# A change to a kernel

A Trainium2 kernel in Tile. Each change is traced through the code before it is run; then its result is given, and at the end why.

## The inputs

From the reference program:

~~~python
D_MODEL = 1024
BATCH = 1
SEQ = 1024
DEPTH = 1
GRID_W = 64
CTX_LEN = 256
D_SSM = D_MODEL // 2
SSM_GROUP_CH = 16
SSM_GROUPS = D_SSM // SSM_GROUP_CH
SSM_STATE = 64
D_POOL = D_MODEL // 2
POOL_WINDOWS = (2, 4, 8, 16)
POOL_GROUP_CH = D_POOL // len(POOL_WINDOWS)
FFN_HIDDEN = ((8 * D_MODEL // 3 + 255) // 256) * 256
RMS_EPS = 1e-6
DT_MIN = 1e-3
DT_MAX = 1e-1
kernel_name = "hybrid_s5_pool_prefix_dit_block"
_drawn_inputs = setup_inputs
def setup_inputs(seed: int = 0) -> dict:
    key = jax.random.key(seed)
    ks = jax.random.split(key, 28)
    f32 = jnp.float32
    def nrm(k, shape, scale):
        return jax.random.normal(k, shape, f32) * scale
    G, P, CH = SSM_GROUPS, SSM_STATE, SSM_GROUP_CH
    n_idx = jnp.arange(P, dtype=f32)
    return {
        "x": nrm(ks[0], (BATCH, SEQ, D_MODEL), 1.0),
        "c": nrm(ks[1], (BATCH, D_MODEL), 1.0),
        "ctx": nrm(ks[2], (BATCH, CTX_LEN, D_MODEL), 1.0),
        "c_ctx": nrm(ks[3], (D_MODEL,), 1.0),
        "w_mod": nrm(ks[4], (DEPTH, D_MODEL, 6 * D_MODEL), 0.5 * D_MODEL ** -0.5),
        "b_mod": nrm(ks[5], (DEPTH, 6 * D_MODEL), 0.01),
        "norm1_g": 1.0 + nrm(ks[6], (DEPTH, D_MODEL), 0.05),
        "norm2_g": 1.0 + nrm(ks[7], (DEPTH, D_MODEL), 0.05),
        "w_in": nrm(ks[8], (DEPTH, D_MODEL, D_SSM + D_POOL + 2 * D_MODEL), D_MODEL ** -0.5),
        "s5_a_re": -0.5 + nrm(ks[9], (DEPTH, 2, G, P), 0.01),
        "s5_a_im": math.pi * n_idx + nrm(ks[10], (DEPTH, 2, G, P), 0.01),
        "s5_log_dt": jax.random.uniform(ks[11], (DEPTH, 2, G), f32, math.log(DT_MIN), math.log(DT_MAX)),
        "s5_b_re": nrm(ks[12], (DEPTH, 2, G, P, CH), (2 * CH) ** -0.5),
        "s5_b_im": nrm(ks[13], (DEPTH, 2, G, P, CH), (2 * CH) ** -0.5),
        "s5_c_re": nrm(ks[14], (DEPTH, 2, G, CH, P), (2 * P) ** -0.5),
        "s5_c_im": nrm(ks[15], (DEPTH, 2, G, CH, P), (2 * P) ** -0.5),
        "s5_d": nrm(ks[16], (DEPTH, D_SSM), 0.5),
        "w_glu": nrm(ks[17], (DEPTH, D_SSM, D_SSM), D_SSM ** -0.5),
        "b_glu": nrm(ks[18], (DEPTH, D_SSM), 0.01),
        "pool_w": nrm(ks[19], (DEPTH, len(POOL_WINDOWS), POOL_GROUP_CH, POOL_GROUP_CH), POOL_GROUP_CH ** -0.5),
        "pool_scale": 1.0 + nrm(ks[20], (DEPTH, D_POOL), 0.1),
        "w_branch_a": nrm(ks[21], (DEPTH, D_SSM, D_MODEL), D_SSM ** -0.5),
        "w_branch_b": nrm(ks[22], (DEPTH, D_POOL, D_MODEL), D_POOL ** -0.5),
        "w_out": nrm(ks[23], (DEPTH, D_MODEL, D_MODEL), D_MODEL ** -0.5),
        "w_ffn_in": nrm(ks[24], (DEPTH, D_MODEL, 2 * FFN_HIDDEN), D_MODEL ** -0.5),
        "w_ffn_out": nrm(ks[25], (DEPTH, FFN_HIDDEN, D_MODEL), FFN_HIDDEN ** -0.5),
        "final_norm_g": 1.0 + nrm(ks[26], (D_MODEL,), 0.05),
    }
def setup_inputs(seed=0):
    import zlib
    import numpy as np
    out = dict(_drawn_inputs(seed))
    spreads = {}
    factors = {'ctx': 64.0,
     'c_ctx': 64.0,
     'b_mod': 5.765,
     'norm1_g': 6.41,
     'norm2_g': 3.575,
     's5_a_re': 64.0,
     's5_a_im': 64.0,
     's5_log_dt': 64.0,
     's5_b_re': 64.0,
     's5_b_im': 64.0,
     's5_c_re': 64.0,
     's5_c_im': 64.0,
     'w_glu': 8.0,
     'b_glu': 64.0,
     'pool_scale': 3.741}
    for name, (base, spread) in spreads.items():
        noise = np.random.default_rng([zlib.crc32(name.encode()), seed]).standard_normal(out[name].shape)
        drawn = base * np.exp(spread * noise) if base else spread * noise
        out[name] = __import__('jax').numpy.asarray(drawn.astype(out[name].dtype))
    for name, factor in factors.items():
        out[name] = (out[name] * factor).astype(out[name].dtype)
    return out
~~~

## The kernel

This version passes the check below. Parts that the changes do not touch are left out, as marked.

~~~python
import math
from collections import deque
from contextlib import ExitStack
import numpy as np
import concourse.bass as bass
import concourse.tile as tile
from concourse import mybir
from concourse.masks import make_identity
F32 = mybir.dt.float32
F32R = mybir.dt.float32r
I32 = mybir.dt.int32
AF = mybir.ActivationFunctionType
OP = mybir.AluOpType
D = 1024
# ... lines 15 to 19 left out
def half_pi_parts():
    parts, rest = [], math.pi / 2
    for _ in range(4):
# ... lines 23 to 34 left out
class Weights:
# ... lines 36 to 75 left out
    def take(self, ahead=1):
# ... lines 77 to 79 left out
        for _ in range(ahead - len(self.ready)):
            self.prep()
        return w
class Kernel:
# ... lines 84 to 90 left out
    def pool(self, name, side="left", bufs=1, space=None):
        kw = {"space": space} if space is not None else {"side": side, "reuse_waits": "tile"}
        return self.tc.tile_pool(name=name, bufs=bufs, **kw)
    def tmp(self):
        return self.const.tile([128, 512], F32, name="tmp", bufs=3)
    def raw(self):
        return self.wp.tile([128, 2048], F32, name="raw", bufs=2)
    def wt(self):
        return self.wp.tile([128, 1024], F32R, name="wt", bufs=5)
    def psum(self):
        return self.ps.tile([128, 512], F32, name="ps")
# ... lines 102 to 109 left out
    def rstd(self, pool, ss, n, tag, bufs=1):
        nc = self.nc
        new = lambda x: pool.tile([128, n], F32, name=tag + x, bufs=bufs)
        v, w, y, t = new("v"), new("w"), new("y"), new("t")
        nc.vector.tensor_scalar(v, ss, 1.0 / D, EPS, op0=OP.mult, op1=OP.add)
        nc.vector.tensor_scalar(w, ss, -0.5 / D, -0.5 * EPS, op0=OP.mult, op1=OP.add)
        nc.vector.tensor_scalar(y.bitcast(I32), v.bitcast(I32), -0.5, 1597463007.0,
                                op0=OP.mult, op1=OP.add)
        for _ in range(3):
# ... lines 119 to 125 left out
    def drain(self, n=None):
        while self.queue and (n is None or n > 0):
            self.queue.popleft()()
            if n is not None:
                n -= 1
    def run(self):
        tc, nc, es = self.tc, self.nc, self.es
        self.const = es.enter_context(self.pool("const"))
        self.wp = es.enter_context(self.pool("weights"))
        self.ps = es.enter_context(self.pool("ps", bufs=8, space=bass.MemoryType.PSUM))
        self.dram = es.enter_context(self.pool("scratch", space=bass.MemoryType.DRAM))
        es.enter_context(tc.manual_schedule())
# ... lines 138 to 148 left out
        hs, par, bpar = ExitStack(), ExitStack(), ExitStack()
        self.par = par.enter_context(self.pool("par", side="right"))
        self.bpar = bpar.enter_context(self.pool("bpar", side="right"))
        self.startup(hs)
        self.input_proj()
        bpar.close()
        vs = ExitStack()
        self.vp = vs.enter_context(self.pool("v"))
        self.sp = vs.enter_context(self.pool("span"))
# ... lines 158 to 162 left out
        self.section = {}
        eps = ExitStack()
        self.chunk_states(eps)
        for d in range(2):
            if f"W{d}" in self.dbg_outs:
                nc.sync.dma_start(self.dbg_outs[f"W{d}"][:, (1-d)*640:(9-d)*640], self.V[d][:, 1-d:9-d].rearrange("p a g b -> p (a g b)"))
        side = self.scan_steps()
        self.gate("b", 1, 2, side)
        self.flush_sections()
        eps.close()
        self.gate("b", 2, 8, side)
        with self.pool("fpool", side="right") as fp:
            loads = [self.f_loads(fp, m) for m in range(2)]
            self.gate("a", 0, 1, side)
            self.gate("a", 1, 2, side, 2)
            for _ in side:
                pass
            for d in range(2):
                if f"V{d}" in self.dbg_outs:
                    for i in range(9):
                        nc.sync.dma_start(self.dbg_outs[f"V{d}"][:, i * 512:i * 512 + 512].rearrange("p (g b) -> p g b", b=16), self.V[d][:, i, :, 0:16])
            for m in range(4):
                self.f_phase(fp, m, loads)
                if m == 1:
                    self.gate("a", 2, 3)
            if "yT" in self.dbg_outs:
                for m in range(4):
                    nc.sync.dma_start(self.dbg_outs["yT"][m * 128:m * 128 + 128], self.yT[m].rearrange("p t n -> p (t n)"))
        par.close()
        vs.close()
        self.ap1 = es.enter_context(self.pool("acts1", side="right"))
        self.bp = es.enter_context(self.pool("bpool", side="right"))
        self.late_gates()
        hs.close()
        self.ap2 = es.enter_context(self.pool("acts2"))
        self.rp = es.enter_context(self.pool("rowsp"))
        merged = self.branches()
        self.ffn(*self.out_proj(merged))
    def weight_order(self):
        W = self.W8 = Weights(self)
        cols = lambda w, c, n: w[:, c:c + n].rearrange("(k p) m -> p k m", p=128)
        two = [(0, 0), (0, 128)]
        w_in = self.w_in[0]
        W.units += W.job([cols(w_in, 896, 128)], 8, 128, [(0, 0)])
        for c in list(range(0, 512, 256)) + list(range(2048, 3072, 256)) + list(range(1024, 2048, 256)):
            W.units += W.job([cols(w_in, c, 256)], 8, 256, two)
            if c == 1280:
                W.units += W.job([self.pool_w[0].rearrange("j c m -> c j m")], 4, 128, [(0, 0)])
        W.units += W.job([cols(self.w_glu[0], 0, 512)], 4, 512, [(0, i * 128) for i in range(4)])
        for c in range(0, D, 256):
            W.units += W.job([cols(w[0], c, 256) for w in (self.w_branch_b, self.w_branch_a)], 4, 256,
                             [(s, i) for i in (0, 128) for s in (0, 1)])
        for b in range(NB):
            g = W.job([cols(self.w_ffn_in[0], b * 256, 256)], 8, 256, two)
            u = W.job([cols(self.w_ffn_in[0], FFN + b * 256, 256)], 8, 256, two)
            W.units += [g[0], u[0], g[1], u[1]]
    def load_small(self, sp, i):
        nc = self.nc
        srcs = (((self.c[0], 8), (self.c_ctx, 8)),
                ((self.b_mod[0], 48), (self.norm1_g[0], 8)),
                ((self.norm2_g[0], 8), (self.pool_scale[0], 4), (self.b_glu[0], 4)))[i]
        self.rows[i] = sp.tile([sum(n for _, n in srcs), 128], F32, name=f"rows{i}")
        at = 0
        for src, n in srcs:
            nc.sync.dma_start(self.rows[i][at:at + n, :], src.rearrange("(k p) -> k p", p=128))
            at += n
        if i == 2:
            self.drow = sp.tile([8, 4, 32], F32, name="drow")
            nc.vector.memset(self.drow, 0.0)
            nc.sync.dma_start(self.drow[:, :, 0:16], self.s5_d[0].rearrange("(u g c) -> u g c", g=4, c=16))
    def constants(self):
        nc, const = self.nc, self.const
        self.ident = const.tile([128, 128], F32, name="ident")
        make_identity(nc, self.ident)
        self.ones = const.tile([128, 128], F32, name="ones")
        nc.vector.memset(self.ones, 1.0)
        self.sgn = const.tile([128, 1], F32, name="sgn")
        nc.vector.memset(self.sgn[0:64], -1.0)
        nc.vector.memset(self.sgn[64:128], 1.0)
        self.nsgn = const.tile([128, 1], F32, name="nsgn")
# ... lines 243 to 252 stand in the diff
        nc, rows = self.nc, self.rows[i]
        n, at = rows.shape[0], (0, 16, 72)[i]
        p = self.psum()
        nc.tensor.transpose(p[:, :n], rows, self.ident[:n, :n])
        if i == 0:
            nc.scalar.activation(self.cols[:, :n], p[:, :n], AF.Silu)
        else:
            nc.vector.tensor_copy(self.cols[:, at:at + n], p[:, :n])
        if i == 1:
            nc.vector.tensor_scalar(self.cols[:, 24:32], self.cols[:, 24:32], 1.0, None, op0=OP.add)
        if i == 2:
# ... lines 264 to 271 stand in the diff
        nc.gpsimd.iota(pos, pattern=[[1, 64]], base=0, channel_multiplier=0,
                       allow_small_or_imprecise_dtypes=True)
        self.inv = const.tile([128, 4, 64], F32, name="inv")
        lo = sp.tile([128, 64], F32, name="plo")
        for j, w in enumerate(WINDOWS):
            o = self.inv[:, j]
            nc.vector.tensor_scalar(lo, pos, float(-(w // 2)), 0.0, op0=OP.add, op1=OP.max)
            nc.vector.tensor_scalar(o, pos, float(w // 2), 64.0, op0=OP.add, op1=OP.min)
            nc.vector.tensor_tensor(o, o, lo, op=OP.subtract)
            nc.vector.reciprocal(o, o)
    def modulate(self, p, w, m, z, dst):
        nc = self.nc
        tmp = self.tmp()
        nc.scalar.activation(tmp[:, :w], p[:, :w], AF.Identity, scale=m[:, 2 + z:3 + z], bias=m[:, z:z + 1])
        nc.vector.tensor_copy(dst[0], tmp[:, :w])
# ... lines 287 to 311 stand in the diff
            nc.sync.dma_start(w, self.w_in[0, k * 128:k * 128 + 128, 512:896])
            slab_raw[k] = w
        def split_slab(k):
            t = self.wt()
            hi, lo = t[:, 0:384], t[:, 384:768]
            nc.scalar.activation(hi, slab_raw[k], AF.Copy)
            (nc.vector if k < 4 else nc.gpsimd).tensor_tensor(lo, slab_raw[k], hi.bitcast(F32), op=OP.subtract)
# ... lines 319 to 326 stand in the diff
                nc.vector.tensor_scalar(x3[:, t0 + i], x3[:, t0 + i], r[:, i:i + 1], None, op0=OP.mult)
# ... lines 328 to 356 stand in the diff
            wh, wl = slabs[kt]
            a = tuple(x[:, kt, q * 512:q * 512 + 512] for x in self.h)
# ... lines 359 to 468 stand in the diff
        self.s5_trans_b("c", 1)
        self.W8.load()
        for n in ("Pr", "Pi"):
            self.dbg(n, getattr(self, n).rearrange("p a b -> p (a b)"))
        self.W8.prep()
        st.close()
        self.mm_ub = mm
    def load_ctx(self):
        nc = self.nc
        self.xc = self.raw().rearrange("p (t d) -> p t d", t=2)
        for t in range(8):
            src = bass.AP(tensor=self.ctx.tensor, offset=self.ctx.offset + t * D,
                          ap=[[8 * D, 8], [64 * D, 4], [1, D]])
            nc.sync.dma_start(self.xc[(t % 4) * 32:(t % 4) * 32 + 32, t // 4], src)
    def scale_ctx(self, sp):
        nc = self.nc
        ss = sp.tile([128, 2, 2], F32, name="css")
        for t in range(2):
            for q in range(2):
                nc.scalar.activation(self.tmp(), self.xc[:, t, q * 512:q * 512 + 512], AF.Square,
                                     accum_out=ss[:, q, t:t + 1])
        nc.vector.tensor_tensor(ss[:, 0], ss[:, 0], ss[:, 1], op=OP.add)
        r = self.rstd(sp, ss[:, 0], 2, "rc")
        for t in range(2):
            nc.vector.tensor_scalar(self.xc[:, t], self.xc[:, t], r[:, t:t + 1], None, op0=OP.mult)
    def input_proj(self):
        nc = self.nc
        st = ExitStack()
        sp = st.enter_context(self.pool("inproj", side="right"))
        new_ut = lambda: sp.tile([128, 8, 160], F32, name="ut")
        ut = new_ut()
        hc = [sp.tile([128, 8, 256], F32R, name=f"hc{i}") for i in range(2)]
        pools = [self.pool_diff(sp, j) for j in range(4)]
        def begin(j, ps):
            next(pools[j])
            pools[j].send(ps)
        def chain(*gens):
            for g in gens:
                yield from g
        mats = chain(self.build_e(sp), self.build_f(sp))
        def pool_steps():
            for j in range(4):
                next(pools[j])
                yield
                if 1 <= j <= 2:
                    begin(j + 1, self.ub[j + 1])
                yield from pools[j]
        pooling = pool_steps()
        for q in range(2):
            self.mm_ub(6, q)
        for kt in range(8):
            if kt == 2:
                self.mm_ub(7, 0)
            if kt == 5:
                self.mm_ub(7, 1)
                begin(0, self.ub[0])
                begin(1, self.ub[1])
            p = self.psum()
            for t in range(2):
                nc.tensor.transpose(p[:, t * 128:t * 128 + 128], self.xc[:, t, kt * 128:kt * 128 + 128], self.ident)
            self.modulate(p, 256, self.mods[:, kt], 1, [b[:, kt] for b in hc])
            if kt >= 5:
                next(pooling, None)
        self.W8.load()
        def side():
            i = 0
            while True:
                next(mats, None)
                if i % 2:
                    next(pooling, None)
                i += 1
                yield
        side = side()
        self.ub.append(self.proj(None, side))
        for m in range(4):
            ps = self.proj(hc, side)
            ut = ut if m == 0 else new_ut()
            for q in range(2):
                nc.scalar.activation(ut[:, 4 - 4 * q:8 - 4 * q, 0:128][:, ::-1],
                                     ps[q].rearrange("p (t n) -> p t n", t=4), AF.Copy)
            nc.scalar.activation(ut[:, :, 128:160][:, ::-1], ps[2][:, :256].rearrange("p (t n) -> p t n", t=8), AF.Copy)
            nc.scalar.dma_start(self.uT[m], ut)
        for g in (mats, pooling):
            for _ in g:
                pass
        st.close()
    def proj(self, hc=None, side=None, ahead=1):
        wh, wl = self.W8.take(ahead)
        ps = [self.psum() for _ in range(3 if hc else 2)]
# ... lines 558 to 566 left out
    def pool_diff(self, ep, j):
# ... lines 568 to 571 left out
        up = ep.tile([128, 80, 16], F32, name="up", bufs=2)
# ... lines 573 to 579 left out
        while True:
            a, b = (1, 0) if width == 2 else (width // 4, width // 4)
            s = ep.tile([128, 80, 16], F32, name="s", bufs=3)
# ... lines 583 to 592 left out
        dn = ep.tile([128, 80, 16], F32, name="s", bufs=3)[:, 0:64].rearrange("p (t i) b -> p t i b", t=8)
# ... lines 594 to 606 left out
    def s5_trans_a(self):
        nc, par = self.nc, self.bpar
        p = self.psum()
        for i in range(3):
            nc.tensor.transpose(p[:, i * 64:i * 64 + 64], self.nat[:, i].rearrange("q s p -> q (s p)"),
                                self.ident[:64, :64])
# ... lines 613 to 629 left out
    def s5_trans_b(self, kind, hf):
        nc = self.nc
        own, exc = (self.own_exc[kind][:, i, :, hf * 8:hf * 8 + 8] for i in range(2))
        p = self.psum()
        for c in range(8):
            nc.tensor.transpose(p[:, c * 64:c * 64 + 64], self.nats[kind][hf * 8 + c], self.ident[:64, :64])
        v = p.rearrange("p (c q) -> p q c", c=8)
        if kind == "c":
            nc.scalar.activation(own, v, AF.Copy, scale=self.nsgn)
        else:
            nc.scalar.activation(own, v, AF.Copy)
        nc.scalar.activation(exc[0:64], v[64:128], AF.Copy)
        nc.scalar.activation(exc[64:128], v[0:64], AF.Copy)
# ... lines 643 to 653 left out
    def s5_discretize_a(self):
        N = 64
        par = self.bpar
# ... lines 657 to 789 left out
    def build_e(self, sp):
        nc = self.nc
        sh = [128, 4, 16, 8]
        before = None
        for i in range(17):
# ... lines 795 to 806 left out
            if before:
                e, dst = before
                p = self.psum()
                for g in range(4):
                    nc.tensor.transpose(p[:, g * 128:g * 128 + 128], e[:, g].rearrange("p c t -> p (c t)"), self.ident)
                et = sp.tile([128, 512], F32, name="out", bufs=2)
# ... lines 813 to 817 left out
    def ef_tiles(self, sp):
        return sp.tile([128, 576], F32, name="ef", bufs=4), sp.tile([128, 576], F32, name="eft", bufs=2)
    def build_f(self, sp):
        nc = self.nc
        sh = [128, 4, 9, 16]
        before, ends = None, None
        kb = {}
        bb = self.own_exc["b"].rearrange("p a q c -> p (a q c)")
        def end(u, p):
# ... lines 827 to 829 left out
            nc.vector.scalar_tensor_tensor(o, self.eyes, self.dcol[:, u:u + 1], o, op0=OP.mult, op1=OP.add)
            src = bass.AP(tensor=b.tensor, offset=b.offset, ap=[b.ap[0], [16, 8], [1, 128]])
            nc.sync.dma_start(self.Md[u // 2][:, :, u % 2], src)
        for i in range(18):
            u, d = i // 2, 1 - i % 2
            if i < 16:
                if d == 1:
                    kb[u] = sp.tile([128, 240], F32, name="kb", bufs=2)
# ... lines 838 to 850 left out
            if before:
# ... lines 852 to 855 left out
                p = self.psum()
                for g in range(4):
                    at = (bd * 32 + bu * 4 + g) * 16
                    nc.tensor.matmul(p[32 * g:32 * g + 32, 0:128], bb[:, at:at + 32],
                                     f[:, g, bd:bd + 8].rearrange("p s c -> p (s c)"),
                                     start=True, stop=True, skip_group_check=True)
# ... lines 862 to 868 left out
    def chunk_states(self, es):
        nc, vp = self.nc, self.vp
        self.V = V = [vp.tile([128, 9, 32, 20], F32, name=f"V{d}") for d in range(2)]
        ep = es.enter_context(self.pool("epool", side="right"))
        U, ET = {}, {}
        def load_u(m, q=nc.sync):
            U[m] = ep.tile([128, 8, 160], F32, name="U", bufs=3)
            q.dma_start(U[m], self.uT[m].rearrange("(g c) t n -> (c t) g n", g=8))
        def load_e(m, d, q=nc.sync):
            ET[m, d] = ep.tile([128, 8, 128], F32, name="ET", bufs=4)
# ... lines 879 to 885 left out
        sections = self.mod_sections((2,), self.work.rearrange("p a n -> p (a n)"),
                                     ep.tile([128, 2, 512], F32, name="eacc"))
        self.s5_powers()
        self.gate("b", 0, 1)
        for m in range(4):
            for d in range(2):
                for g0, n in ((0, 3), (3, 3), (6, 2)):
                    p = self.psum()
                    for i in range(n):
                        nc.tensor.matmul(p[:, i * 160:i * 160 + 160], ET[m, d][:, g0 + i], U[m][:, g0 + i],
                                         start=True, stop=True, skip_group_check=True)
# ... lines 897 to 907 left out
    def scan_steps(self):
        nc, sp, V = self.nc, self.sp, self.V
# ... lines 910 to 937 left out
        X = work[:, 0:4].rearrange("p (z i) (s q) -> p z (i s) q", z=2, q=64)
        tot = [V[0][:, 8], V[1][:, 0]]
        for lo, first, n in ((16, 0, 4), (0, 4, 15)):
            for d in range(2):
                src = tot[d][:, :, lo:lo + n] if d == 0 or n == 4 else tot[d][:, :, 1:16]
                x = X[:, 0, first:first + n, d * 32:d * 32 + 32].rearrange("p b g -> p g b")
                C.tensor_copy(x if d == 0 else x[:, :, ::-1], src)
            A.activation(X[0:64, 1, first:first + n], X[64:128, 0, first:first + n], AF.Copy)
            A.activation(X[64:128, 1, first:first + n], X[0:64, 0, first:first + n], AF.Copy)
# ... lines 947 to 949 left out
        for k in range(18):
            C.tensor_tensor(b, X[:, ::-1, k], self.AI[:, ::-8], op=OP.mult)
            C.tensor_tensor(a, X[:, :, k], ar, op=OP.mult)
            C.tensor_tensor(X[:, :, k + 1], X[:, :, k + 1], b, op=OP.add)
            C.tensor_tensor(X[:, :, k + 1], X[:, :, k + 1], a, op=OP.add)
# ... lines 955 to 957 left out
        for d in range(2):
            x, xs = (X[:, z, 3:19, d * 32:d * 32 + 32].rearrange("p b g -> p g b") for z in range(2))
# ... lines 960 to 974 left out
    def f_loads(self, fp, m):
        nc = self.nc
        Fw = fp.tile([128, 2, 8, 128], F32, name="Fw", bufs=2)
        nc.sync.dma_start(Fw, self.Fd[m])
        M = fp.tile([128, 4, 2, 128], F32, name="M", bufs=2)
        nc.sync.dma_start(M, self.Md[m].rearrange("(g c) t u n -> c t g u n", g=4)[0:16].rearrange(
            "c t g u n -> (c t) g (u n)").rearrange("p g (u n) -> p g u n", u=2))
        U = fp.tile([128, 8, 128], F32, name="U2", bufs=2)
        nc.sync.dma_start(U, self.uT[m].rearrange("(g c) t n -> (c t) g n", g=8)[:, :, 0:128])
        return Fw, M, U
    def f_phase(self, fp, m, loads):
# ... lines 986 to 988 left out
        for hf in range(2):
            p = self.psum()
            for i in range(4):
                g = hf * 4 + i
                o = p[:, i * 128:i * 128 + 128]
                nc.tensor.matmul(o, M[:, i, hf], U[:, g], start=True, stop=False, skip_group_check=True)
                for d in range(2):
                    nc.tensor.matmul(o, Fw[:, d, g], self.V[d][:, d:d + 8, m * 8 + g, 0:16],
                                     start=False, stop=(d == 1), skip_group_check=True)
# ... lines 998 to 1002 left out
    def at1(self, dt=F32R):
        return self.ap1.tile([128, 512], dt, name="a1", bufs=36)
    def at2(self, dt=F32R):
        return self.ap2.tile([128, 512], dt, name="a2", bufs=32)
    def ld(self, src=None):
        t = self.bp.tile([128, 512], F32, name="ld", bufs=7)
# ... lines 1009 to 1019 left out
    def mod_sections(self, todo, work=None, sums=None):
# ... lines 1021 to 1023 left out
        def load(i):
            if i < n:
                h, k = divmod(i, 8)
                c = todo[h // 2] * D + h % 2 * 512
                w[i] = self.ld() if work is None else work[:, i % 6 * 512:i % 6 * 512 + 512]
                nc.sync.dma_start(w[i], self.w_mod[0, k * 128:k * 128 + 128, c:c + 512])
        def finish(h):
            s, q = todo[h // 2], h % 2
            if q == 0:
                self.section[s] = self.const.tile([128, 8], F32, name=f"cols{s}")
            cols = self.section[s]
            p, a = self.psum(), acc.pop(h)[0]
            for j in range(4):
                nc.tensor.matmul(p[:, j:j + 1], a[:, j * 128:j * 128 + 128], self.ones[:, 0:1],
                                 start=(j == 0), stop=True, skip_group_check=True)
            b = 16 + s * 8 + q * 4
            nc.vector.tensor_tensor(cols[:, 4 * q:4 * q + 4], p[:, :4], self.cols[:, b:b + 4], op=OP.add)
            if q == 1 and s in (2, 5):
                nc.sync.dma_start(self.gd[s // 3].rearrange("(k p) -> p k", p=128), cols)
            if q == 1 and s == 4:
                nc.vector.tensor_scalar(cols, cols, 1.0, None, op0=OP.add)
                nc.vector.tensor_tensor(cols, cols, self.cols[:, 72:80], op=OP.mult)
        def flush(age=0):
            for h in [h for h, (_, i) in acc.items() if i is not None and at[0] - i >= age]:
                finish(h)
        self.flush_sections = flush
        def steps():
            for i in range(ahead):
                load(i)
            for i in range(n):
                at[0] = i
                h, k = divmod(i, 8)
                c = self.cols[:, k:k + 1]
# ... lines 1057 to 1067 left out
    def row(self, src, name):
        row = self.rp.tile([128, 1024], F32, name=name)
        self.nc.sync.dma_start(row, bass.AP(tensor=src.tensor, offset=src.offset, ap=[[0, 128], [1, D]]))
        return row
    def late_gates(self):
# ... lines 1073 to 1075 left out
        def tiles():
# ... lines 1077 to 1082 left out
            for i, (kind, j, q, _) in enumerate(srcs):
# ... lines 1084 to 1088 left out
        def pool_mm(j):
            ps = [self.psum() for _ in range(2)]
            self.mm3(ps, ph[:, j], pl[:, j], ds.pop(j), True, True)
            row = []
            for q in range(2):
                t = self.tmp()
                nc.vector.tensor_scalar(t, ps[q], self.cols[:, 80 + j:81 + j], None, op0=OP.mult)
# ... lines 1096 to 1114 left out
    def branch(self, acts, left, side=None):
        wh, wl = self.W8.take(min(2, left))
        ps = [self.psum() for _ in range(2)]
# ... lines 1118 to 1122 left out
    def branches(self):
        nc = self.nc
        ya = []
        for m in range(4):
# ... lines 1127 to 1130 left out
            for q in range(2):
                t, u = self.ld(), self.ld()
                nc.scalar.activation(t, ps[q], AF.Sigmoid, bias=self.cols[:, 84 + m:85 + m])
# ... lines 1134 to 1163 left out
    def out_proj(self, merged):
        nc, W = self.nc, self.W
        def mm(p, k, t, q):
            s = slice((t % 4) * 128, (t % 4) * 128 + 128)
            mh, ml = (a[:, s] for a in merged[k][t // 4])
            wh, wl = W[k, q]
            nc.tensor.matmul(p, mh, wh, start=(k == 0), stop=False)
            nc.tensor.matmul(p, mh, wl, start=False, stop=False)
            nc.tensor.matmul(p, ml, wh, start=False, stop=(k == 7))
        x1 = [[None, None] for _ in range(8)]
        xl = {}
        def load_x(t, q):
            src = bass.AP(tensor=self.x.tensor, offset=self.x.offset + t * D + q * 512,
                          ap=[[8 * D, 8], [64 * D, 16], [1, 512]])
            xl[t, q] = self.ld(src)
# ... lines 1179 to 1181 left out
        ps = [self.psum() for _ in range(8)]
        for k in range(8):
# ... lines 1184 to 1186 left out
            if k >= 6:
                load_x(2 * k - 12, 0)
                load_x(2 * k - 11, 0)
            for t in range(8):
                mm(ps[t], k, t, 0)
                if k == 7:
                    if t + 4 < 8:
                        load_x(t + 4, 0)
                    evac(ps[t], t, 0)
        h2 = [[None, None] for _ in range(8)]
# ... lines 1197 to 1200 left out
        def scale(t):
            xs[t] = [self.at1(F32) for _ in range(2)]
            for q in range(2):
                nc.vector.tensor_scalar(xs[t][q], x1[t][q], rs[t], None, op0=OP.mult)
        def trans(hh):
            for kt in range(8):
                p = self.psum()
                for i in range(4):
                    nc.tensor.transpose(p[:, i * 128:i * 128 + 128],
                                        xs[hh * 4 + i][kt // 4][:, (kt % 4) * 128:(kt % 4) * 128 + 128], self.ident)
                tm = self.ld()
                if kt % 2:
                    nc.vector.tensor_scalar(tm, p, sc2[:, kt:kt + 1], sh2[:, kt:kt + 1], op0=OP.mult, op1=OP.add)
                else:
                    nc.scalar.activation(tm, p, AF.Identity, scale=sc2[:, kt:kt + 1], bias=sh2[:, kt:kt + 1])
                h2[kt][hh] = self.split_a(tm, self.at2 if kt < 4 else self.at1, None, nc.vector if kt % 2 else None)
                yield
        load_x(0, 1)
        load_x(1, 1)
        self.W8.prep()
        self.W8.prep()
        steps = trans(0)
        for t in range(8):
            p = self.psum()
            for k in range(8):
                mm(p, k, t, 1)
                if t == 6 and k in (0, 2, 4, 6, 7) or t == 5 and k in (3, 5, 7):
                    next(steps)
            if t + 2 < 8:
                load_x(t + 2, 1)
# ... lines 1231 to 1242 left out
        return x1, h2, trans(1)
    def row_rstd(self, xt, tag):
        nc, bp = self.nc, self.bp
        ss = bp.tile([128, 2], F32, name=tag + "ss", bufs=2)
        for q in range(2):
            nc.scalar.activation(self.tmp(), xt[q], AF.Square, accum_out=ss[:, q:q + 1])
        s1 = bp.tile([128, 1], F32, name=tag + "s1", bufs=2)
        nc.vector.tensor_tensor(s1, ss[:, 0:1], ss[:, 1:2], op=OP.add)
        return self.rstd(bp, s1, 1, tag, 6)
    def ffn(self, x1, h2, trans1):
# ... lines 1253 to 1263 left out
        def mms(ps, w, qs, side=None):
            for k in range(8):
                self.mm3([ps[q] for q in qs], w[0][:, k], w[1][:, k], [h2[k][q] for q in qs], k == 0, k == 7)
                for _ in range((0, 1, 1, 1, 1, 2, 2, 0)[k] if side else 0):
                    next(side, None)
        def evac(m, pg, pu, qs):
            ts = [self.tmp() for _ in qs]
# ... lines 1271 to 1276 left out
        def part_a(m, sides=()):
# ... lines 1278 to 1280 left out
            pg = [self.psum() for _ in range(2)]
# ... lines 1282 to 1288 left out
            pu = [self.psum() for _ in range(2)]
# ... lines 1290 to 1295 left out
        def part_a_halves(m, between, side=None):
            wg = self.W8.take()
            wu = self.W8.take(0)
            for q in range(2):
                pg, pu = {q: self.psum()}, {q: self.psum()}
# ... lines 1301 to 1305 left out
                if q == 0:
                    between()
# ... lines 1308 to 1313 left out
        def part_b(ms, done=None):
            for t in range(8):
                for q in range(2):
                    p = self.psum()
# ... lines 1318 to 1323 left out
        def between():
            for _ in range(8):
                next(sections, None)
        def rest():
            for _ in sections:
# ... lines 1329 to 1332 left out
        part_a_halves(0, between, trans1)
# ... lines 1334 to 1345 left out
    def finish(self, xt, t):
        nc = self.nc
        r = self.row_rstd(xt, "f")
        for q in range(2):
            o = self.ld()
            nc.vector.scalar_tensor_tensor(o, xt[q], r, self.fin[:, q * 512:q * 512 + 512], op0=OP.mult, op1=OP.mult)
            dst = bass.AP(tensor=self.out.tensor, offset=self.out.offset + t * D + q * 512,
                          ap=[[8 * D, 8], [64 * D, 16], [1, 512]])
            nc.sync.dma_start(dst, o)
_INS = ["x", "c", "ctx", "c_ctx", "w_mod", "b_mod", "norm1_g", "norm2_g", "w_in", "s5_a_re", "s5_a_im",
# ... lines 1356 to 1358 left out
def kernel(**inputs):
# ... lines 1360 to 1372 left out
    with _tile.TileContext(nc, schedule_with_timeline_sim=True) as tc:
        with ExitStack() as es:
# ... lines 1375 to 1377 left out
~~~

## The check

Each version is built for the chip and then run in the instruction-level simulator with its race detector on. The run must end, and the outputs must be finite and agree with the reference within bounds. A version can fail by a data race, a semaphore race, a deadlock, NaN or inf, wrong values, a read of memory that it has not written, or a refusal by the build. The simulator fills memory that was never written with NaN and refuses most reads of bytes that still belong to an earlier tile. Tile gives a tile its slot at its first write; tiles of one tag take their slots in the order in which the code first writes them, while other ready work may be reordered; a deadlock over slots is found when the kernel is built. The race detector takes semaphore waits and drains, with what follows from them, as order. Queue order serves between TensorE's matmuls and transposes, except in the row-tile case below; on another engine it does not order a compute instruction's write after an earlier compute instruction's read, whatever the distance. It also counts as data races, when nothing orders them, two engines on one PSUM bank and 32-partition quadrant, reads included; two matmuls from different row tiles of one tiling mode into one bank and quadrant; and two Pool instructions in which different Q7 cores both read or both write the same 16 partitions, the cores being counted from each operand's start partition. A wait on an engine's compute instruction covers its earlier compute instructions. Most reads of SBUF or PSUM bytes last written under another tensor's name are refused, padding included.

## Change 1, to the kernel above

~~~diff
--- before.py
+++ after.py
@@ -243,10 +243,13 @@
         nc.vector.memset(self.nsgn[0:64], 1.0)
         nc.vector.memset(self.nsgn[64:128], -1.0)
         self.cols = const.tile([128, 88], F32, name="cols")
-    def warm_up(self):
+        self.eyes = self.bpar.tile([128, 16], F32, name="eyes")
+        nc.vector.reduce_sum(self.eyes, self.ident.rearrange("p (j c) -> p c j", c=32)[:, 0:16],
+                             axis=mybir.AxisListType.X)
+    def warm_up(self, n):
         nc = self.nc
         p = self.psum()
-        for i in range(12):
+        for i in range(n):
             nc.tensor.matmul(p[:, :128], self.ident, self.ident, start=True, stop=True)
         nc.scalar.activation(self.cols[:, 0:1], self.sgn, AF.Silu)
     def columns(self, i):
@@ -264,8 +267,6 @@
             nc.tensor.transpose(p[:, 96:104], self.drow.rearrange("u g c -> u (g c)"), self.ident[:8, :8])
             self.dcol = self.bpar.tile([128, 8], F32, name="dcol")
             nc.vector.tensor_copy(self.dcol, p[:, 96:104])
-            self.eyes = self.bpar.tile([128, 16], F32, name="eyes")
-            nc.vector.reduce_sum(self.eyes, self.ident.rearrange("p (g c) -> p c g", c=32)[:, 0:16], axis=mybir.AxisListType.X)
     def window_sizes(self, sp):
         nc, const = self.nc, self.const
         pos = sp.tile([128, 64], F32, name="pos")
@@ -287,25 +288,22 @@
         nc.gpsimd.tensor_tensor(dst[1], tmp[:, :w], dst[0].bitcast(F32), op=OP.subtract)
     def startup(self, hs):
         nc = self.nc
-        st, early = ExitStack(), ExitStack()
+        st = ExitStack()
         sp = st.enter_context(self.pool("startup", side="right"))
-        ep = early.enter_context(self.pool("early"))
+        self.hp = hs.enter_context(self.pool("h"))
+        self.h = [self.hp.tile([128, 8, 1024], F32R, name=f"h{i}") for i in range(2)]
         x3 = sp.tile([128, 8, 1024], F32, name="x3")
         def load_x(t):
             src = bass.AP(tensor=self.x.tensor, offset=self.x.offset + t * D,
                           ap=[[8 * D, 8], [64 * D, 16], [1, D]])
             nc.sync.dma_start(x3[:, t], src)
         wm = {}
-        def load_mod_part(kp, s, k0=0, n=8):
-            if k0 == 0:
-                wm[kp, s] = (ep.tile([128, 8, 256], F32, name=f"wm{kp}{s}") if kp < 2 else
-                             sp.tile([128, 8, 256], F32, name="wm", bufs=2))
-            c = s * D + kp * 256
-            nc.sync.dma_start(wm[kp, s][:, k0:k0 + n], self.w_mod[0, k0 * 128:(k0 + n) * 128, c:c + 256].rearrange(
-                "(k p) m -> p k m", p=128))
-        def load_mod(kp):
+        def load_mod(kp, i):
+            wm[kp, i] = sp.tile([128, 4, 2, 256], F32, name="wm", bufs=3)
             for s in range(2):
-                load_mod_part(kp, s)
+                c = s * D + kp * 256
+                nc.sync.dma_start(wm[kp, i][:, :, s], self.w_mod[0, i * 512:i * 512 + 512, c:c + 256].rearrange(
+                    "(k p) m -> p k m", p=128))
         slabs, slab_raw = {}, {}
         def load_slab(k):
             w = sp.tile([128, 384], F32, name="slab", bufs=3)
@@ -319,8 +317,7 @@
             slabs[k] = (hi, lo)
         ss = sp.tile([128, 8], F32, name="ss")
         def squares(t):
-            junk = sp.tile([128, 1024], F32, name="junk")
-            nc.scalar.activation(junk, x3[:, t], AF.Square, accum_out=ss[:, t:t + 1])
+            nc.scalar.activation(self.h[1][:, 7], x3[:, t], AF.Square, accum_out=ss[:, t:t + 1])
         def scales(t0, n):
             r = self.rstd(sp, ss[:, t0:t0 + n], n, f"r{t0}")
             for i in range(n):
@@ -328,29 +325,33 @@
         self.mods = self.bpar.tile([128, 8, 4], F32, name="mods")
         rows = {}
         def mod_rows(kp):
-            rows[kp] = sp.tile([2, 2, 256], F32, name="mrow", bufs=2)
+            rows[kp] = sp.tile([128, 512], F32, name="mrow")
             p = self.psum()
-            for s in range(2):
-                for k in range(8):
-                    nc.tensor.matmul(p[:2, s * 256:s * 256 + 256], self.cols[:, k:k + 9:8], wm[kp, s][:, k],
-                                     start=(k == 0 and s == 0), stop=(k == 7), skip_group_check=True)
-            nc.vector.tensor_copy(rows[kp].rearrange("z s m -> z (s m)"), p[:2])
+            for i in range(2):
+                for j in range(4):
+                    nc.tensor.matmul(p[32 * j:32 * j + 32], ccols[:, i * 4 + j],
+                                     wm[kp, i][:, j].rearrange("p s m -> p (s m)"),
+                                     start=(i == 0), stop=(i == 1), skip_group_check=True)
+            nc.vector.tensor_copy(rows[kp], p)
         def mod_cols(kts):
             p = self.psum()
             for kt in kts:
                 for s in range(2):
                     c = (kt % 2) * 128
-                    nc.tensor.transpose(p[:, (kt % 2) * 4 + 2 * s:(kt % 2) * 4 + 2 * s + 2],
-                                        rows[kt // 2][:, s, c:c + 128], self.ident[:2, :2])
+                    nc.tensor.matmul(p[:, (kt % 2) * 4 + 2 * s:(kt % 2) * 4 + 2 * s + 2],
+                                     rows[kt // 2][:, s * 256 + c:s * 256 + c + 128], self.eyes[:, 0:2],
+                                     start=True, stop=True, skip_group_check=True)
             for kt in kts:
                 m, o = self.mods[:, kt], (kt % 2) * 4
                 nc.vector.tensor_scalar(m[:, 0:2], p[:, o:o + 2], self.cols[:, 16 + kt:17 + kt], None, op0=OP.add)
                 nc.vector.tensor_scalar(m[:, 2:4], p[:, o + 2:o + 4], self.cols[:, 24 + kt:25 + kt],
                                         self.cols[:, 64 + kt:65 + kt], op0=OP.add, op1=OP.mult)
-        def trans(kt, hh):
+        def trans(kt, hh, between=None):
             p = self.psum()
             for i in range(4):
                 nc.tensor.transpose(p[:, i * 128:i * 128 + 128], x3[:, 4 * hh + i, kt * 128:kt * 128 + 128], self.ident)
+            if between:
+                mod_cols(between)
             dst = [a[:, kt, hh * 512:hh * 512 + 512] for a in self.h]
             self.modulate(p, 512, self.mods[:, kt], 0, dst)
         def mm(kt, q):
@@ -359,110 +360,108 @@
             for j in range(3):
                 c = slice(j * 128, j * 128 + 128)
                 self.mm3([self.ub[j][q]], wh[:, c], wl[:, c], [a], kt == 0, kt == 7)
+        def slab(k):
+            split_slab(k)
+            if k + 3 < 8:
+                load_slab(k + 3)
         self.rows = {}
         self.load_small(sp, 0)
-        load_mod_part(0, 0, 0, 4)
-        load_mod_part(0, 0, 4, 4)
-        load_mod_part(0, 1)
+        for t in range(4):
+            load_x(t)
+        load_mod(0, 0)
+        self.load_small(sp, 1)
+        load_mod(0, 1)
+        load_slab(0)
         self.constants()
-        self.warm_up()
+        self.warm_up(12)
         self.window_sizes(sp)
         self.s5_load_a(sp)
         self.columns(0)
-        load_mod_part(1, 0)
-        self.load_small(sp, 1)
-        load_mod_part(1, 1)
-        load_mod(2)
-        for t in range(4):
-            load_x(t)
-        load_slab(0)
-        load_slab(1)
+        ccols = sp.tile([128, 8, 32], F32, name="ccols")
+        nc.gpsimd.memset(ccols, 0.0)
+        nc.vector.tensor_copy(ccols[:, :, 0:2], self.cols[:, 0:16].rearrange("p (z k) -> p k z", z=2))
         for t in range(4, 8):
             load_x(t)
-        load_slab(2)
-        mod_rows(0)
+        load_mod(1, 0)
+        load_slab(1)
         self.s5_trans_a()
         self.s5_discretize_a()
-        self.drain(24)
-        mod_rows(1)
-        self.columns(1)
-        mod_cols((0, 1))
-        self.drain(10)
         for t in range(4):
             squares(t)
-        mod_cols((2, 3))
+        self.drain(20)
         scales(0, 2)
-        mod_rows(2)
         scales(2, 2)
-        early.close()
-        self.hp = hs.enter_context(self.pool("h"))
-        self.h = [self.hp.tile([128, 8, 1024], F32R, name=f"h{i}") for i in range(2)]
-        load_mod(3)
-        self.load_small(sp, 2)
+        self.columns(1)
+        self.drain(10)
+        mod_rows(0)
+        load_mod(1, 1)
         self.s5_load_b()
         self.s5_load_c()
+        load_slab(2)
         split_slab(0)
-        split_slab(1)
-        for t in range(4, 7):
+        trans(0, 0, (0, 1))
+        load_mod(2, 0)
+        self.load_small(sp, 2)
+        for t in range(4, 8):
             squares(t)
-        trans(0, 0)
         trans(1, 0)
-        squares(7)
-        scales(4, 4)
-        trans(2, 0)
-        mod_cols((4, 5))
         self.ub = [[self.psum() for _ in range(2)] for _ in range(3)]
-        def slab(k):
-            split_slab(k)
-            if k + 1 < 8:
-                load_slab(k + 1)
         mm(0, 0)
+        scales(4, 2)
+        slab(1)
+        scales(6, 2)
+        mm(1, 0)
+        trans(0, 1)
+        trans(1, 1)
+        self.drain(6)
+        mm(0, 1)
+        mod_rows(1)
+        load_mod(2, 1)
+        load_slab(3)
+        load_mod(3, 0)
+        self.load_ctx()
+        mm(1, 1)
+        trans(2, 0, (2, 3))
         slab(2)
         trans(3, 0)
-        self.drain(6)
-        mm(1, 0)
+        self.drain(12)
+        mm(2, 0)
         slab(3)
-        trans(0, 1)
-        self.drain(6)
-        mm(2, 0)
-        trans(1, 1)
-        self.drain(6)
+        trans(2, 1)
+        self.drain(12)
         mm(3, 0)
-        trans(2, 1)
-        slab(4)
-        self.drain(6)
-        mm(0, 1)
         trans(3, 1)
         self.s5_trans_b("b", 0)
         self.drain(14)
-        mm(1, 1)
-        trans(4, 0)
+        mm(2, 1)
+        mod_rows(2)
+        load_mod(3, 1)
         self.s5_trans_b("b", 1)
-        self.load_ctx()
         self.drain(14)
-        mm(2, 1)
+        mm(3, 1)
+        trans(4, 0, (4, 5))
+        slab(4)
+        trans(5, 0)
+        self.drain(14)
+        mm(4, 0)
         trans(4, 1)
         slab(5)
+        self.columns(2)
         self.drain(14)
-        mm(3, 1)
-        trans(5, 0)
+        mm(5, 0)
+        trans(5, 1)
         slab(6)
-        self.drain(14)
         mod_rows(3)
-        mm(4, 0)
-        self.columns(2)
+        mm(4, 1)
         mod_cols((6, 7))
-        trans(5, 1)
-        mm(4, 1)
         self.scale_ctx(sp)
         self.drain()
         trans(6, 0)
         trans(6, 1)
         slab(7)
-        mm(5, 0)
+        mm(5, 1)
         self.s5_bbar()
         self.drain()
-        mm(5, 1)
         trans(7, 0)
         trans(7, 1)
         self.s5_trans_b("c", 0)
~~~

### Trace

1. Hunks in order.
 - `constants`: `self.eyes` ([128,16], bpar) is built there from `ident`; `warm_up(n)` is called with 12. `columns(2)` loses the old `eyes`.
 - `startup`: pool `early` goes; pool `h` and both `h` tiles come first. `load_mod(kp, i)` fills `wm` [128,4,2,256], bufs=3.
 - `squares` dumps into `self.h[1][:, 7]` instead of `junk`.
 - `mod_rows` writes four PSUM quadrants and `mrow` [128,512]; `mod_cols` uses matmuls against `eyes[:, 0:2]`; `trans` may call `mod_cols` between its transposes and its modulate.
 - `slab(k)` loads `k + 3`; `ccols` [128,8,32] is new; the order of loads, drains, `trans`, `mm` and `load_ctx` is rewritten.

2. `eyes`. The view `"p (j c) -> p c j"` with c=32, cut to `[:, 0:16]`, is [128,16,4]. Its sum over j gives 1 where p % 32 == c. `make_identity` writes `ident` just before, and bpar is open until after `input_proj`, where `build_f` reads `eyes`. The values equal the old ones.

3. `ccols`. GpSimd zeroes all 8x32 columns in SBUF. VectorE then copies `self.cols[:, 0:16]` as (z k) to k z, so `ccols[:, k, z]` = cols[8z+k], the same pair that `self.cols[:, k:k + 9:8]` named. `columns(0)` precedes the copy. Columns 2 to 31 stay zero, so no unwritten byte reaches the matmul. The cross-engine write order falls to Tile's dependency on the same tile.

4. `mod_rows`, run by hand. i=0, j=0: stationary `ccols[:, 0]` [128,32], moving `wm[kp,0][:, 0]` [128,512], output partitions 0..31, start. i=0, j=3: rows k=3, partitions 96..127, start. i=1, j=0: k=4, partitions 0..31, accumulates. i=1, j=3: k=7, stop. The load puts rows `i*512 + j*128 + p` at `[p, j]`, which matches k = 4i+j.
 Does a later start clear another group's bits? The Trainium skill's PSUM page states that on trn2 the clearing covers the bank times the quadrants written. Each group owns one whole quadrant, so j=1's start leaves j=0 alone. K is 128 throughout, so there is one row tile and only column tiles differ; queue order serves. The output is 512 fp32, one bank, and all 128 partitions are written before `tensor_copy(rows[kp], p)`.

5. `mod_cols`. Output [128,2] = sum over p of `rows[p, s*256+c+m] * eyes[p, z]`. That adds rows z, 32+z, 64+z and 96+z, the four partial sums of step 4. These hold k = {0,4}, {1,5}, {2,6}, {3,7}, so the total covers all eight. Column `(kt%2)*4 + 2*s + z` is the old layout. Each matmul has start and stop and its own columns; clearing bits keeps data, and nothing accumulates. Both operands are F32 in SBUF. `columns(1)` writes cols 16..71, covering 16+kt, 24+kt and 64+kt, before the first call.

6. `mrow` has one buffer. The order is mod_rows(0), mod_cols (0,1), mod_rows(1), (2,3), mod_rows(2), (4,5), mod_rows(3), (6,7). Every reader precedes the next writer in code, so the slot frees in time.

7. `wm` slots with three buffers: (0,0), (0,1), (1,0) fill them. (1,1) follows mod_rows(0) and takes a freed slot; (2,0) takes the other. (2,1) and (3,0) follow mod_rows(1). (3,1) follows mod_rows(2), which frees (2,0) and (2,1). Live never exceeds three.

8. `slab` slots. Does load 4 ahead of load 3 break the rotation? Loads run 0,1,2; split 0; slab(1) splits 1 and loads 4; explicit load 3; slab(2) splits 2 and loads 5; slab(3) splits 3 and loads 6; slab(4) splits 4 and loads 7. Live sets are {0,1,2}, {2,4}, {2,4,3}, {4,3,5}, {4,5,6}, {5,6,7}. Three suffice and every split has its load earlier. Even if load 6 waited for tile 4's slot, split 4 needs only load 4, issued earlier. `wt` has five buffers and at most three slabs live together here.

9. `squares` into `h[1][:, 7]`: 1024 columns of F32R match x3's 1024, ScalarE writes SBUF. Who reads the junk? Nobody: `mm(7, ...)` comes in `input_proj`, after `trans(7, 0)` and `trans(7, 1)` overwrite both halves. All eight squares precede them, and the name is the same tile, so GpSimd's later write gets a tracked wait.

10. Readiness of x3 and h. scales(0,2), (2,2) precede trans(0,0); scales(4,2), (6,2) precede trans(0,1). The `mm` order for q=0 is 0,1,2,3,4,5 and for q=1 the same, each after its `trans` and slab. kt=6 and 7 follow in `input_proj`, so start is first and stop last. trans(2,0,(2,3)), trans(4,0,(4,5)) and mod_cols (6,7) each write their mods before the modulates that read them.

11. PSUM slots in `trans(2, 0, (2, 3))`: `ub` holds 6, the transposes' `p` is the 7th, mod_cols' `p` the 8th of 8. The prior holder of that 8th, such as mod_rows(1)'s `p` or a `trans` bank, is evacuated by instructions that need nothing from here. No cycle. At trans(0,0,(0,1)) `ub` has not been written at all.

12. `load_ctx` moved before `s5_trans_b("b", ...)`. It takes `self.raw()`, bufs=2. Could `nats` for b and c hold both slots? Each kind is 16 blocks of 128 columns, exactly 2048, a suggestive size, but the lines of `s5_load_b` and `s5_load_c` are left out. If it were so, the sync DMA would wait for the transposes of `s5_trans_b("b", 1)`. What the printed PE work up to there needs (load_mod(2,1), load_slab(3)) is issued before `load_ctx`; slab 5, slab 6 and load_mod(3,1) are needed only later. So no cycle closes from printed lines, though a stricter builder order could. This stays open as a risk.

13. Drains. Before `s5_trans_b("b", 0)` the old code drained 24+10+6+6+6+6 = 58 closures before the 14 that follow, and the new one 20+10+6+12+12 = 60. Both empty the queue before `s5_bbar`. `columns(2)` still precedes `build_f`'s use of `dcol`. The closures themselves are left out.

14. Space. `wm` grows from 16 to 24 KiB, `ccols` adds 1 KiB, `junk` frees 4 and `mrow` 2: about +3 KiB in `startup` beside `h`. `early` (32 KiB) gave way to `h` (64 KiB) before too, so the peak grows little. The total cannot be formed from printed lines.

15. Weighing. The arithmetic of the quadrant split, the slots and the readiness all close. The riskiest new access is the four interleaved groups in one bank, closed by `p[32 * j:32 * j + 32]` with `start=(i == 0)`, one whole quadrant per group. The residual risks are a slot deadlock over `raw` and the small space growth, neither shown by a printed line. The forecast is that the version passes.

Verdict before the run: it passes the check (chance of passing: 77 in 100).

### Result

The version passed the check.

## Why change 1 passed

A near version read memory that it had not written, or went out of bounds:

~~~text
RuntimeError: Attempt to read data for sbuf tensor mods_129 (id: 10) accessed memory that's uninitialized
~~~

From that version to this one:

~~~diff
--- before.py
+++ after.py
@@ -347,8 +347,10 @@
                 nc.vector.tensor_scalar(m[:, 2:4], p[:, o + 2:o + 4], self.cols[:, 24 + kt:25 + kt],
                                         self.cols[:, 64 + kt:65 + kt], op0=OP.add, op1=OP.mult)
-        def trans(kt, hh):
+        def trans(kt, hh, between=None):
             p = self.psum()
             for i in range(4):
                 nc.tensor.transpose(p[:, i * 128:i * 128 + 128], x3[:, 4 * hh + i, kt * 128:kt * 128 + 128], self.ident)
+            if between:
+                mod_cols(between)
             dst = [a[:, kt, hh * 512:hh * 512 + 512] for a in self.h]
             self.modulate(p, 512, self.mods[:, kt], 0, dst)
@@ -398,6 +400,5 @@
         load_slab(2)
         split_slab(0)
-        trans(0, 0)
-        mod_cols((0, 1))
+        trans(0, 0, (0, 1))
         load_mod(2, 0)
         self.load_small(sp, 2)
@@ -421,6 +422,5 @@
         self.load_ctx()
         mm(1, 1)
-        trans(2, 0)
-        mod_cols((2, 3))
+        trans(2, 0, (2, 3))
         slab(2)
         trans(3, 0)
@@ -440,6 +440,5 @@
         self.drain(14)
         mm(3, 1)
-        mod_cols((4, 5))
-        trans(4, 0)
+        trans(4, 0, (4, 5))
         slab(4)
         trans(5, 0)
~~~

The place most easily broken is the order between the write and the read of `self.mods`. `self.modulate(p, 512, self.mods[:, kt], 0, dst)` reads two of the four columns of `mods[:, kt]`, column 2 as scale and column 0 as bias of the ScalarE activation. Only `mod_cols` writes them, in its two `tensor_scalar` lines. Tile derives its waits from the order of the code, so a read coded before its first write gets no wait for that write.

Here `trans` calls `mod_cols(between)` after the four transposes and before the modulate. `trans(0, 0, (0, 1))` therefore fills `mods` for kt 0 and 1 before the first read. `trans(2, 0, (2, 3))` does the same for 2 and 3.

The near version coded `trans(0, 0)` and then `mod_cols((0, 1))`, so its first modulate read `mods[:, 0]`, which no earlier line writes. The message names `mods_129` as uninitialized. It does not name the instruction; that first activation is the likely one. `trans(2, 0)` before `mod_cols((2, 3))` had the same fault, behind the first. The deciding rule, that unwritten memory may as a rule not be read, comes from the check's text and the message.

The split sums hold too: each j owns one quadrant, and the Trainium skill's PSUM page limits a start's clearing to the bank and the quadrants written.

On a chip. No chip run of this version is shown, and a pass in the simulator leaves that open.

The trace in hindsight. Step 10 decided the case, since it set the writes of `mods` before the modulates that read them. Its list gives (2, 3), (4, 5) and (6, 7) but omits (0, 1), the pair on which the near version most likely stopped. Step 11 mentions `trans(0, 0, (0, 1))` only for its PSUM slots, and step 15 ranked the quadrant groups as the riskiest access instead.

The recounts agree: 58 against 60 drained closures, +3 KiB in `startup`, eight PSUM tiles at `trans(2, 0, (2, 3))`, and at most three live `wm` tiles. Step 12 guessed at what holds the `raw` slots, and step 14 could not form the space total. The result closes both risks without filling in those lines: the build found no slot deadlock and the space sufficed.

To carry over. When a change moves the call that fills a parameter tile around a helper that reads it, check for every index, the first included, that the write stands in the code before the helper's read.
